# A change to a kernel

A Trainium2 kernel in raw Bass. Each change is traced through the code before it is run; then its result is given, and at the end why.

## The inputs

From the reference program:

~~~python
D_MODEL = 1024
BATCH = 1
SEQ = 256
DEPTH = 2
N_A_LAYERS = DEPTH // 2
N_B_LAYERS = DEPTH - N_A_LAYERS
CONV_WIDTH = 3
D_FF = 2816
N_HEADS = 8
QK_NOPE_DIM = 128
QK_ROPE_DIM = 64
V_HEAD_DIM = 128
Q_LORA_RANK = 512
KV_LORA_RANK = 256
ROPE_THETA = 10000.0
RMS_EPS = 1e-6
Q_BLOCK = 128
DEPTH_2 = 1
GRID_W = 64
CTX_LEN = 256
N_MIXERS = 3
EPS = 1e-6
D_FF_2 = 4 * D_MODEL
N_DIRS = 2
GLA_HEADS = 4
GLA_DK = D_MODEL // 2
GLA_DV = D_MODEL
GLA_HK = GLA_DK // GLA_HEADS
GLA_HV = GLA_DV // GLA_HEADS
GLA_IN = 2 * GLA_DK + 2 * GLA_DV
GLA_GATE_RANK = 16
GLA_TAU = 16.0
GLA_CHUNK = 64
MLSTM_HEADS = 4
MLSTM_INNER = 2 * D_MODEL
MLSTM_HD = MLSTM_INNER // MLSTM_HEADS
MLSTM_QKV_BLOCK = 4
MLSTM_N_BLOCKS = MLSTM_INNER // MLSTM_QKV_BLOCK
MLSTM_CONV = 4
MLSTM_CHUNK = 64
POOL_WINDOWS = (2, 4, 8, 16)
POOL_GROUP = D_MODEL // len(POOL_WINDOWS)
_drawn_inputs = setup_inputs
def setup_inputs(seed=0):
    out = dict(first_inputs(seed))
    for name, value in second_inputs(seed + 1).items():
        if name != "x":
            out[name + "_2"] = value
    return out
def setup_inputs(seed=0):
    import zlib
    import numpy as np
    out = dict(_drawn_inputs(seed))
    spreads = {}
    factors = {'b_mix_norm': 8.0,
     'b_q_norm': 8.0,
     'kv_in_norm': 8.0,
     'kv_norm': 8.0,
     'ffn_norm': 3.268,
     'final_norm': 2.715,
     'ada_b_2': 3.254,
     'norm1_g_2': 6.989,
     'norm2_g_2': 19.681,
     'gla_b_a_2': 6.241,
     'gla_g_head_2': 8.0,
     'final_g_2': 7.732}
    for name, (base, spread) in spreads.items():
        noise = np.random.default_rng([zlib.crc32(name.encode()), seed]).standard_normal(out[name].shape)
        drawn = base * np.exp(spread * noise) if base else spread * noise
        out[name] = jnp.asarray(drawn.astype(out[name].dtype))
    for name, factor in factors.items():
        out[name] = (out[name] * factor).astype(out[name].dtype)
    return out
~~~

## The kernel

This version passes the check below. Parts that the changes do not touch are left out, as marked.

~~~python
from contextlib import ExitStack, contextmanager
import numpy as np
import concourse.bass as bass
from concourse import mybir
F32 = mybir.dt.float32
F32R = mybir.dt.float32r
ALU = mybir.AluOpType
ACT = mybir.ActivationFunctionType
AX = mybir.AxisListType
P = 128
T = 256
D = 1024
DC = D // P
FF = 2816
FC = FF // P
HEADS = 8
HP = HEADS // 2
RQ = 512 // P
RK = 256 // P
GH = 4
CH = 64
# ... lines 22 to 25 left out
INV_TAU = 1.0 / 16.0
RING = 4
LEAD = 3
BLK = 8
# ... lines 30 to 34 left out
VEC = {}
# ... lines 36 to 49 left out
class Counts:
    def __init__(self, eng):
        self.eng, self.n, self.i, self.per, self.start = eng, {}, None, {}, {}
    def value(self, sem, extra=0):
        n = self.n.get(sem.name, 0) + extra
        if self.i is None or not self.per.get(sem.name):
# ... lines 56 to 62 left out
    def take(self, sem, by=1):
        self.n[sem.name] = self.n.get(sem.name, 0) + by
        self.eng.wait_ge(sem, self.value(sem))
    def sig(self, ins, sem, by=1):
        self.n[sem.name] = self.n.get(sem.name, 0) + by
        ins.then_inc(sem, by)
# ... lines 69 to 82 left out
def at(t, k):
    return t[:, k * T:(k + 1) * T] if isinstance(k, int) else t[:, bass.ds(k * T, T)]
def program(nc, stream, xT, ctxT, vec, cst, rot, wa1, wa2, ada, out):
    ctx = ExitStack()
    def sb(name, cols, dt=F32, stack=ctx, rows=P):
        return stack.enter_context(nc.sbuf_tensor(name, [rows, cols], dt))
    with ctx:
# ... lines 90 to 110 left out
        ck = sb("ck", GH * T, F32, stage)
        cval = sb("cval", 2 * D, F32, stage)
        kt = sb("kt", 2 * GH * P, F32, stage)
# ... lines 114 to 157 left out
        zhi = sb("zhi", DC * T, F32R, stage)
        zlo = sb("zlo", DC * T, F32R, stage)
        a32 = sb("a32", DC * T, F32, stage)
        gq = sb("gq", GH * T, F32, stage)
        gk = sb("gk", GH * T, F32, stage)
        gv = sb("gv", 2 * D, F32, stage)
        rsil = sb("rsil", DC * T, F32, stage)
        t1 = sb("t1", T, F32, stage, rows=32)
        za = sb("za", GH * T, F32, stage)
        zm = sb("zm", GH * T, F32, stage)
        pb = sb("pb", GH * (T + 1), F32, stage)
        one_t = sb("one_t", T, F32, stage)
        qd = [sb(f"qd{d}", GH * T, F32, stage) for d in range(2)]
        ki = [sb(f"ki{d}", GH * T, F32, stage) for d in range(2)]
        kw = [sb(f"kw{d}", GH * 2 * CH, F32, stage) for d in range(2)]
        qk = [sb(f"qk{d}", GH * T, F32, stage) for d in range(2)]
        qf = [sb(f"qf{d}", GH * T, F32, stage) for d in range(2)]
# ... lines 175 to 183 left out
        ps = [ctx.enter_context(nc.psum_tensor(f"ps{i}", [P, 512], F32)) for i in range(8)]
        STAT = ps[4]
        named = {}
        def ev(name):
            if name not in named:
                named[name] = ctx.enter_context(nc.semaphore(name))
            return named[name]
# ... lines 191 to 194 left out
        tile_read = ev("tile_read")
        xhi_ready = ev("xhi_ready")
        x_ready = ev("x_ready")
# ... lines 198 to 219 left out
        ones, ident = cst_of("ones"), cst_of("ident")
        block = ctx.enter_context(nc.Block())
        @block.sync
        def _(sp):
            def load_group(first, done):
                for j in range(RING):
                    if done is not None:
                        sp.wait_ge(lo_ready[j], done)
                    sp.dma_start(raw[:, j * D:(j + 1) * D], stream[first + j]).then_inc(raw_ready[j], 16)
# ... lines 229 to 242 left out
        def _(pool):
            c = Counts(pool)
            added = ev("ada_added")
            def weighted(b, scalar, acc):
                dst = ada_acc[:, acc * D:(acc + 1) * D]
# ... lines 248 to 251 left out
                c.sig(pool.tensor_tensor(dst, dst, ada_p[:, :], ALU.add), added)
                c.again(added)
            pool.wait_ge(ev("sc_ready"), 1)
            for s in range(6):
# ... lines 256 to 263 left out
                def two_rows(k, last):
                    for b in range(2):
# ... lines 266 to 269 left out
                        if not last:
                            pool.wait_ge(ev("sc_ready"), 1)
                            pool.dma_start(ada_w[:, b * D:(b + 1) * D], ada[k + (s * DC + b + 2)])\
                                .then_inc(ev(f"ada_ready{b}"), 16)
                with c.loop(DC // 2 - 1, {added: 4 * len(accs), ev("ada_ready0"): 16, ev("ada_ready1"): 16}) as i:
# ... lines 275 to 280 stand in the diff
            tile = [0]
            tiles_per = [0]
            def tile_free(n, lag):
                if c.i is not None:
                    pe.wait_ge(tile_read, c.i * tiles_per[0] + (n - lag + 1))
                elif n - lag + 1 > 0:
                    pe.wait_ge(tile_read, n - lag + 1)
            def slot_of_next_unit():
                u = c.n.get("unit", 0)
                pe.wait_ge(lo_ready[u % RING], c.slot_value(u))
                c.n["unit"] = u + 1
                return u % RING
            def units(n, K, hi, lo, sizes=(BLK,), lag=RING, chunks=None, then=None):
                blk = 0
                for j in range(n):
                    slot = slot_of_next_unit()
                    for b in range(sizes[j % len(sizes)]):
                        t, k = tile[0] + blk // K, blk % K
                        if k == 0:
                            tile_free(t, lag)
                        dst = ps[t % lag][:, 0:T]
                        w = slice(slot * D + b * P, slot * D + (b + 1) * P)
                        if chunks is not None and j == 0:
                            c.take(chunks)
                        pe.matmul(dst, whi[:, w], at(hi, k), start=(k == 0), stop=False)
                        pe.matmul(dst, whi[:, w], at(lo, k), start=False, stop=False)
                        last = pe.matmul(dst, wlo[:, w], at(hi, k), start=False, stop=(k == K - 1))
                        blk += 1
                    c.sig(last, pe_units)
                    if then is not None and j == 0:
                        then()
                tile[0] += blk // K
            def looped(times, n, K, hi, lo, sizes=(BLK,), lag=RING):
                t = tile[0]
                tiles_per[0] = sum(sizes[j % len(sizes)] for j in range(n)) // K
# ... lines 316 to 323 stand in the diff
                        for tk in range(2):
                            t = tile[0] + 2 * pair + tk
                            dst = ps[t % RING][:, :]
                            tok = slice(k * T + tk * P, k * T + (tk + 1) * P)
                            if first:
                                tile_free(t, RING)
                            pe.matmul(dst, hi[:, tok], whi[:, w], start=first, stop=False)
# ... lines 331 to 336 stand in the diff
            roots_besides = [0]
            def stat_of(pieces, width=T):
                c.n["root_ready"] = c.n.get("stat_ready", 0) + roots_besides[0]
                c.again(root_ready)
                for k, piece in enumerate(pieces):
                    last = pe.matmul(STAT[:, 0:width], ones, piece, start=(k == 0), stop=(k == len(pieces) - 1))
                c.sig(last, stat_ready)
# ... lines 344 to 346 left out
            def ada_sums(s, acc, at_col):
                pe.wait_ge(ev("ada_piece"), s + 1)
                for m in range(DC):
                    last = pe.matmul(ps[7][:, at_col * DC + m:at_col * DC + m + 1],
                                     ada_acc[:, acc * D + m * P:acc * D + (m + 1) * P], ones[:, 0:1],
                                     start=True, stop=True)
                last.then_inc(ev("ada_summed"), 1)
            pe.wait_ge(ev("tables"), 32)
            units(3 * DC, DC, xhi, xlo, chunks=x_ready, then=stat)
            units(DC, DC, yhi, ylo, chunks=y_ready)
            units(4, DC, xhi, xlo, chunks=x_ready, then=stat)
# ... lines 358 to 362 left out
            units(4, DC, xhi, xlo, chunks=x_ready, then=stat)
            units(4, DC, ohi, olo, chunks=x_ready)
# ... lines 365 to 375 left out
            def scores(hd):
# ... lines 377 to 379 left out
                for q in range(2):
# ... lines 381 to 384 left out
                    last = pe.matmul(o, qr[:, hd // 2 * T + q * P:hd // 2 * T + (q + 1) * P],
                                     kr[:, hd % 2 * T:hd % 2 * T + keys], start=False, stop=True)
                last.then_inc(ev("scores"), 1)
            def turn(hd):
# ... lines 389 to 391 left out
                for s in range(3):
                    o = hd % 3 * 3 * P + s * P
                    last = pe.transpose(ps[2 + hd % 2][:, s * P:(s + 1) * P], sm[:, o:o + P], ident)
                last.then_inc(ev("turned"), 1)
            x_before = c.n["x_ready"]
            def values(hd):
                pe.wait_ge(ev("turned_read"), hd + 1)
                if hd >= 2:
                    pe.wait_ge(x_ready, x_before + hd - 1)
# ... lines 401 to 417 left out
            units(4, DC, xhi, xlo, chunks=x_ready, then=stat)
# ... lines 419 to 423 left out
            def gate_in(n):
                for k in range(DC):
                    last = pe.matmul(ps[7][0:32, 0:T], wa1s[:, k * 32:(k + 1) * 32], at(a32, k),
                                     start=(k == 0), stop=(k == DC - 1))
                last.then_inc(ev("gate_in"), 1)
            def gate_out(n, d):
                i = 2 * n + d
                pe.wait_ge(ev("gate_in_read"), n + 1)
                if i:
                    pe.wait_ge(ev("gate_read"), i)
                for m in range(GH):
                    last = pe.matmul(ps[5 + m // 2][:, m % 2 * T:(m % 2 + 1) * T],
                                     wa2s[:, (d * GH + m) * P:(d * GH + m + 1) * P], t1[:, :], start=True, stop=True)
                last.then_inc(ev("gate_out"), 1)
# ... lines 438 to 441 left out
            units(8, DC, xhi, xlo, chunks=x_ready)
            gate_in(0)
            gate_out(0, 0)
# ... lines 445 to 475 stand in the diff
                dst = ps[n % 4]
                if n >= 4:
                    pe.wait_ge(ev("gla_masked"), n - 3)
                o = hd * T
                for b in range(2):
                    c0 = 2 * P * b
                    pe.matmul(dst[:, c0:c0 + P], ki[d][:, o + b * P:o + (b + 1) * P],
                              qd[d][:, o + b * P:o + (b + 1) * P], start=True, stop=True)
                    keys = kw[d][:, (hd * 2 + b) * CH:(hd * 2 + b + 1) * CH]
                    if d == 0:
                        pe.matmul(dst[0:CH, c0 + CH:c0 + P], keys, qd[d][:, o + b * P + CH:o + (b + 1) * P],
                                  start=True, stop=True)
                    else:
                        pe.matmul(dst[CH:P, c0:c0 + CH], keys, qd[d][:, o + b * P:o + b * P + CH],
                                  start=True, stop=True)
                k0, q0 = (o, o + P) if d == 0 else (o + P, o)
                pe.matmul(dst[:, P:2 * P], qk[d][:, k0:k0 + P], qk[d][:, q0:q0 + P], start=True, stop=True)\
                    .then_inc(ev("gla_scores"), 1)
            def gla_values(hd):
                pe.wait_ge(ev("gla_masked"), 2 * hd + 2)
# ... lines 496 to 498 left out
                for vc in range(2):
                    o = ps[5 + hd % 2][:, vc * T:(vc + 1) * T]
                    v = hd * T + vc * P
                    pe.matmul(o, state[:, v:v + P], at(qf[0], hd), start=True, stop=False)
                    pe.matmul(o, state[:, GH * T + v:GH * T + v + P], at(qf[1], hd), start=False, stop=False)
                    pe.matmul(o, gv[:, v:v + P], att[:, a0:a0 + T], start=False, stop=False)
                    pe.matmul(o, gv[:, D + v:D + v + P], att[:, a1 + P:a1 + 3 * P], start=False, stop=False)
                    pe.matmul(o[:, P:T], gv[:, D + v:D + v + P], att[:, a0 + T:a0 + 3 * P], start=False, stop=False)
                    last = pe.matmul(o[:, 0:P], gv[:, v:v + P], att[:, a1:a1 + P], start=False, stop=True)
# ... lines 508 to 513 stand in the diff
                if hd + 2 < GH:
                    gla_scores(2 * hd + 4)
# ... lines 516 to 519 left out
            units(DC, DC, zhi, zlo, chunks=y_ready)
            stat()
            units(4, DC, xhi, xlo, chunks=x_ready)
# ... lines 523 to 527 left out
        def _(act):
# ... lines 529 to 531 left out
            def hi(n=1):
                for _ in range(n):
                    u = c.n.get("hi_ready", 0)
                    if u >= UNITS:
                        return
                    s = u % RING
                    landed = 16 * (u // RING + 1)
                    if c.i is not None:
                        landed = c.i * (4 * c.per["hi_ready"]) + landed
                    act.wait_ge(raw_ready[s], landed)
                    if u >= RING:
                        act.wait_ge(pe_units, c.value(hi_ready, 1 - RING))
                    c.sig(act.activation(whi[:, s * D:(s + 1) * D], raw[:, s * D:(s + 1) * D], ACT.Copy), hi_ready)
# ... lines 545 to 557 left out
            def ffn_up(conv):
                base = VEC[conv][0]
                def steps(i, first):
                    for j in range(4):
# ... lines 562 to 576 left out
                        c.sig(act.activation(at(cv, j), U[:, j * (T + 2) + 2:(j + 1) * (T + 2)], ACT.Copy,
                                             scale=vt_col(i * 12 + (base + 3 * j + 2))), tap_ready)
# ... lines 579 to 587 left out
            def resid(units_per, gain, gained=None):
# ... lines 589 to 591 left out
                with c.loop(2, per) as i:
                    for m in range(4):
# ... lines 594 to 596 left out
                        if gain:
                            c.sig(act.activation(at(xhi, i * 4 + m), at(h, i * 4 + m), ACT.Copy,
                                                 scale=vt[:, bass.ds(i * 4 + (VEC[gain][0] + m), 1)]), xhi_ready)
# ... lines 600 to 603 left out
            act.activation(sc[:, :], vt[:, VEC["c"][0]:VEC["c"][0] + 16], ACT.Silu).then_inc(ev("sc_ready"), 1)
# ... lines 605 to 610 left out
            with c.loop(2, {hi_ready: 12, u_ready: 4, tap_ready: 4, y_f32: 4, yhi_ready: 4}) as i:
                for j in range(4):
# ... lines 613 to 615 left out
                    c.sig(act.activation(at(cv, j), U[:, j * (T + 2) + 2:(j + 1) * (T + 2)], ACT.Copy,
                                         scale=vt[:, bass.ds(i * 12 + (VEC["conv_mix"][0] + 3 * j + 2), 1)]), tap_ready)
                    hi()
# ... lines 619 to 621 left out
            c.n["tile_read"] = 3 * DC
# ... lines 623 to 627 left out
            for u in range(4):
                hi()
                for k in range(2 * u, 2 * u + 2):
                    c.sig(act.activation(at(ohi, k), at(h, k), ACT.Copy, scale=col("g_mix1", k)), xhi_ready)
            c.take(tile_read, 2)
            act.activation(ksq[:, :], kf[:, :], ACT.Square).then_inc(ev("kv_squares"), 1)
            hi(4)
# ... lines 635 to 639 left out
            act.activation(khi[:, :], kf[:, :], ACT.Copy).then_inc(ev("khi_ready"), 1)
            act.wait_ge(ev("q_normed"), 1)
# ... lines 642 to 648 stand in the diff
                    for q in range(2):
                        s0 = hd % 3 * 3 * P + q * P
                        s = sm[:, s0:s0 + (q + 1) * P]
                        last = act.activation(s, s, ACT.Exp, bias=mx[:, m0 + 2 + q:m0 + 3 + q],
                                              accum_out=mx[:, m0 + 4 + q:m0 + 5 + q])
                    last.then_inc(ev("exps"), 1)
                if 1 <= hd <= HEADS:
                    g = hd - 1
                    act.wait_ge(ev("turned"), g + 1)
                    if g >= 2:
# ... lines 659 to 677 stand in the diff
                                          bias=col("b_gate", i % 2 * GH + m))
                last.then_inc(ev("gate_abs"), 1)
                act.wait_ge(ev("gate_abs"), i + 1)
                act.activation(za[:, :], za[:, :], ACT.Exp, scale=-1.0).then_inc(ev("gate_exp"), 1)
                act.wait_ge(ev("gate_exp"), i + 1)
# ... lines 683 to 702 stand in the diff
            modulated(xhi)
            hi(8)
# ... lines 705 to 737 stand in the diff
                sqrt_stat(2 * P)
                for vc in range(2):
                    c.take(y_f32)
                    c.sig(act.activation(at(zhi, 2 * hd + vc), at(rsil, 2 * hd + vc), ACT.Copy), yhi_ready)
            resid(1, None)
            sqrt_stat(D)
            modulated(xhi)
            c.n["pe_units"] = UNITS - 2 * MC
            with c.loop(MC // 4, {hi_ready: 4, pe_units: 4, tile_read: 4, y_f32: 4, yhi_ready: 4}) as i:
# ... lines 747 to 750 left out
                for j in range(4):
                    hi()
                    c.take(pe_units)
                    c.sig(act.activation(at(mr, j), ps[j][:, 0:T], ACT.Relu), tile_read)
# ... lines 755 to 757 left out
            def mlp_down(first):
                for m in range(2):
                    hi(4)
                    c.take(tile_read)
                    square(h, first + m, m)
# ... lines 763 to 767 left out
        def _(dve):
            c = Counts(dve)
            tile = [0]
            def lo(n=1):
                for _ in range(n):
                    u = c.n.get("unit", 0)
                    if u >= UNITS:
                        return
                    w = slice(u % RING * D, (u % RING + 1) * D)
                    c.take(hi_ready)
                    dve.tensor_tensor(wlo[:, w], raw[:, w], whi[:, w], ALU.subtract).then_inc(lo_ready[u % RING], 1)
                    c.n["unit"] = u + 1
# ... lines 780 to 782 left out
            def result(n_units, width=T):
                if n_units:
                    c.take(pe_units, n_units)
                tile[0] += 1
                return ps[(tile[0] - 1) % RING][:, 0:width]
# ... lines 788 to 837 left out
                with c.loop(FC // 2 - 1, {hi_ready: 4, "unit": 4, pe_units: 4, tile_read: 4, tap_ready: 4,
                                          conv_ready: 4, sil_ready: 2, y_f32: 2, yhi_ready: 2, y_ready: 2,
                                          seq_dve: 4}) as i:
# ... lines 841 to 847 left out
            def resid(units_per, gain, gate=None, gained=False):
# ... lines 849 to 851 left out
                per = {hi_ready: n, "unit": n, pe_units: n, tile_read: 4, sq_ready: squares, ssum_ready: squares}
                if gain:
                    per |= {xhi_ready: 4, x_ready: 4}
                with c.loop(2, per) as i:
# ... lines 856 to 863 left out
                    for m in range(4):
                        lo(units_per)
                        r, hm = result(units_per), at(h, i * 4 + m)
                        if gate is None:
                            ins = dve.tensor_tensor(hm, r, hm, ALU.add)
                        else:
                            ins = dve.scalar_tensor_tensor(out=hm, in0=r, scalar=mod[:, bass.ds(i * 4 + (gate + m), 1)],
# ... lines 871 to 884 left out
            with c.loop(2, {hi_ready: 12, "unit": 12, pe_units: 12, tile_read: 12, u_ready: 4, tap_ready: 4,
                            y_f32: 4, yhi_ready: 4, y_ready: 4, seq_dve: 8}) as i:
# ... lines 887 to 910 left out
            for u in range(4):
# ... lines 912 to 916 left out
                dst = at(kf, u) if u < RK else at(rt, u - RK)
# ... lines 918 to 928 left out
            for k in range(RK):
                last = dve.scalar_tensor_tensor(out=at(kf, k), in0=at(kf, k), scalar=col("g_kv", k), in1=rk[:, :],
                                                op0=ALU.mult, op1=ALU.mult)
            last.then_inc(ev("kv_normed"), 1)
            dve.wait_ge(ev("khi_ready"), 1)
            dve.tensor_tensor(klo[:, :], kf[:, :], khi[:, :], ALU.subtract).then_inc(ev("kv_latent"), 1)
            reciprocal_root(rq)
            for k in range(RQ):
                last = dve.scalar_tensor_tensor(out=at(cf, k), in0=at(cf, k), scalar=col("g_q", k), in1=rq[:, :],
                                                op0=ALU.mult, op1=ALU.mult)
            last.then_inc(ev("q_normed"), 1)
            dve.wait_ge(ev("chi_ready"), 1)
            dve.tensor_tensor(clo[:, :], cf[:, :], chi[:, :], ALU.subtract).then_inc(ev("q_latent"), 1)
            for u in range(2):
                lo()
                for m in range(4):
                    c.sig(dve.tensor_copy(at(kn, 4 * u + m), result(m == 0)), tile_read)
            lo(2)
            for n in range(2):
                for tk in range(2):
                    c.sig(dve.tensor_copy(vv[:, tk * D + n * 512:tk * D + (n + 1) * 512],
                                          result(2 if n + tk == 0 else 0, 512)), tile_read)
            for u in range(4):
                lo()
                for m in range(2):
                    c.sig(dve.tensor_scalar(at(qn, 2 * u + m), result(m == 0), QK_SCALE, None, ALU.mult), tile_read)
            for u in range(4):
                lo()
                for m in range(2):
                    c.sig(dve.tensor_scalar(at(rt, m), result(m == 0), QK_SCALE, None, ALU.mult), tile_read)
                c.again(tile_read)
                dve.tensor_tensor(at(rt, 2), at(rt, 0), rot_of("cos_q"), ALU.mult)
# ... lines 961 to 967 stand in the diff
                    if hd >= 3:
                        dve.wait_ge(ev("turned"), hd - 2)
                    dve.tensor_tensor(sm[:, s0:s0 + 3 * P], ps[hd % 2][:, 0:3 * P], rot_of("mask_s"), ALU.add)\
                        .then_inc(ev("masked"), 1)
                    dve.wait_ge(ev("masked"), hd + 1)
                    dve.tensor_reduce(mx[:, m0:m0 + 1], sm[:, s0:s0 + P], AX.X, ALU.max)
                    link(dve.tensor_reduce(mx[:, m0 + 1:m0 + 2], sm[:, s0 + P:s0 + 3 * P], AX.X, ALU.max))
                    dve.tensor_scalar(mx[:, m0 + 2:m0 + 4], mx[:, m0:m0 + 2], -1.0, None, ALU.mult)\
                        .then_inc(ev("negmax"), 1)
                if 1 <= hd <= HEADS:
                    g = hd - 1
                    s0, m0 = g % 3 * 3 * P, g % 3 * 8
                    dve.wait_ge(ev("exps"), g + 1)
                    link(dve.reciprocal(mx[:, m0 + 6:m0 + 8], mx[:, m0 + 4:m0 + 6]))
# ... lines 982 to 989 stand in the diff
            reciprocal_root(rstd)
            pads = U[:, :].rearrange("p (j t) -> p j t", t=T + 2)[:, :, 0:2]
# ... lines 992 to 998 stand in the diff
                                                       in1=rstd[:, :], op0=ALU.mult, op1=ALU.mult), seq_dve)
                    if 1 <= k <= DC:
                        c.again(seq_dve, 1 if k < DC else 0)
                        c.sig(dve.tensor_scalar(at(a32, k - 1), at(a32, k - 1), mod[:, s0 + k - 1:s0 + k], None, ALU.add),
                              a_ready)
                    if k >= 2:
# ... lines 1005 to 1010 stand in the diff
                v = by_head(pb, T + 1)[:, :, first:first + step * (n - 1) + 1:step]
                return v.unsqueeze(3).to_broadcast([P, GH, n, width])
            def one_border(first):
# ... lines 1014 to 1019 stand in the diff
                last.then_inc(ev("gate_read"), 1)
                dve.wait_ge(ev("gate_read"), i + 1)
                dve.wait_ge(ev("gate_ln"), i + 1)
                link(dve.tensor_tensor(zm[:, :], zm[:, :], za[:, :], ALU.subtract))
                for m in range(GH):
# ... lines 1025 to 1059 stand in the diff
            link(dve.tensor_tensor(mod[:, 48:64], ps[7][:, 48:64], vt[:, b_ada:b_ada + 16], ALU.add))
            for n, (scale, gain) in enumerate(((8, "g_n1"), (32, "g_n2"), (56, "g_n1"))):
                link(dve.scalar_tensor_tensor(out=gmod[:, n * DC:(n + 1) * DC], in0=mod[:, scale:scale + DC], scalar=1.0,
# ... lines 1063 to 1066 left out
            for k in range(DC):
                ins = dve.scalar_tensor_tensor(out=at(h, k), in0=at(h, k), scalar=col("g_fin1", k), in1=rstd[:, :],
                                               op0=ALU.mult, op1=ALU.mult)
            link(ins)
            reciprocal_root(rstd)
            modulated(h, 0, 0, xlo)
            dve.memset(one_t[:, :], 1.0)
            link(dve.memset(pb[:, :], 0.0))
            for m in range(GH):
                lo()
                c.sig(dve.tensor_scalar(at(gq, m), result(1), GLA_SCALE, None, ALU.mult), tile_read)
            for m in range(GH):
                lo()
                c.sig(dve.tensor_copy(at(gk, m), result(1)), tile_read)
# ... lines 1081 to 1123 stand in the diff
                        dve.wait_ge(ev("state_out"), 1)
                    dve.tensor_copy(kt[:, tk * GH * P:(tk + 1) * GH * P], ps[7][:, :]).then_inc(ev("ctx_turned_read"), 1)
# ... lines 1126 to 1131 stand in the diff
                    dve.wait_ge(ev("gla_out"), n // 2 - 1)
                dve.tensor_tensor(att[:, n % 4 * 3 * P:(n % 4 + 1) * 3 * P], ps[n % 4][:, 0:3 * P],
# ... lines 1134 to 1139 stand in the diff
                    gla_mask(2 * hd + 5)
                reciprocal_root(rstd)
                for vc in range(2):
                    k = 2 * hd + vc
                    tmp = at(zm, vc)
                    ins = dve.scalar_tensor_tensor(out=tmp, in0=ps[5 + hd % 2][:, vc * T:(vc + 1) * T],
                                                   scalar=col("g_head", k), in1=rstd[:, :], op0=ALU.mult, op1=ALU.mult)
                    if vc == 1:
                        ins.then_inc(ev("gla_read"), 1)
# ... lines 1149 to 1155 stand in the diff
                    c.take(yhi_ready)
                    c.sig(dve.tensor_tensor(at(zlo, k), at(rsil, k), at(zhi, k), ALU.subtract), y_ready)
            resid(1, None, gate=2 * DC)
            reciprocal_root(rstd)
            modulated(h, DC, 3 * DC, xlo)
            with c.loop(MC // 4, {hi_ready: 4, "unit": 4, tile_read: 4, y_f32: 4, yhi_ready: 4,
                                  y_ready: 4}) as i:
                def inner_lo(j):
                    c.take(yhi_ready)
                    c.sig(dve.tensor_tensor(at(mlo, i * 4 + j), at(ms, j), at(mhi, i * 4 + j), ALU.subtract), y_ready)
                for j in range(4):
# ... lines 1167 to 1170 left out
                    lo()
# ... lines 1172 to 1174 left out
            def mlp_down(first):
                for m in range(2):
                    lo(4)
                    c.take(pe_units, 4)
                    hm = at(h, first + m)
                    c.sig(dve.scalar_tensor_tensor(out=hm, in0=ps[m][:, 0:T],
                                                   scalar=mod[:, 5 * DC + first + m:5 * DC + first + m + 1]
                                                   if isinstance(first, int) else mod[:, bass.ds(first + (5 * DC + m), 1)],
                                                   in1=hm, op0=ALU.mult, op1=ALU.add), tile_read)
                    add_square(m)
            with c.loop(DC // 2 - 1, {hi_ready: 8, "unit": 8, pe_units: 8, tile_read: 2, sq_ready: 2,
                                      ssum_ready: 2}) as i:
# ... lines 1187 to 1196 left out
def tiles(w, order=None, pad=0):
    K, M = w.shape[0] // P, w.shape[1] // P
# ... lines 1199 to 1204 left out
def wide(w):
    K, M = w.shape[0] // P, w.shape[1] // 512
    return w.reshape(K, P, M, 4, P).transpose(2, 0, 3, 1, 4).reshape(-1, P, P)
def lay_out(a):
# ... lines 1209 to 1221 left out
    parts = [
# ... lines 1223 to 1275 left out
~~~

## The check

Each version is built for the chip and then run in the instruction-level simulator with its race detector on. The run must end, and the outputs must be finite and agree with the reference within bounds. A version can fail by a data race, a semaphore race, a deadlock, NaN or inf, wrong values, a read of memory that it has not written, or a refusal by the build. The simulator fills memory that was never written with NaN and refuses most reads of bytes that still belong to an earlier tile.

## Change 1, to the kernel above

~~~diff
--- before.py
+++ after.py
@@ -275,6 +275,24 @@
                     two_rows(i * 2, False)
                 two_rows(DC - 2, True)
                 pool.engine_nop().then_inc(ev("ada_piece"), 1)
+            def by_head(t):
+                return t[:, :].rearrange("p (m t) -> p m t", t=T)
+            def times(t, factor):
+                return pool.tensor_tensor(t, t, factor, ALU.mult)
+            for d in range(2):
+                n = 4 * d
+                pool.wait_ge(ev("factors"), n + 1)
+                times(qd[d][:, :], gq[:, :])
+                times(ki[d][:, :], gk[:, :])
+                pool.wait_ge(ev("factors"), n + 2)
+                first, second = (gk, gq) if d == 0 else (gq, gk)
+                times(by_head(qk[d])[:, :, 0:P], by_head(first)[:, :, 0:P])
+                times(by_head(qk[d])[:, :, P:T], by_head(second)[:, :, P:T])
+                pool.wait_ge(ev("factors"), n + 3)
+                times(kw[d][:, :].rearrange("p (m c t) -> p m c t", m=GH, c=2),
+                      gk[:, :].rearrange("p (m c t) -> p m c t", m=GH, c=4)[:, :, d::2, :])
+                pool.wait_ge(ev("factors"), n + 4)
+                times(qf[d][:, :], gq[:, :]).then_inc(ev("decayed"), 1)
         @block.tensor
         def _(pe):
             c = Counts(pe)
@@ -316,8 +334,8 @@
                 with c.loop(times, {"unit": n, pe_units: n}):
                     units(n, K, hi, lo, sizes, lag)
                 tile[0] = t + times * tiles_per[0]
-            def moving(parts, hi, lo):
-                for unit in parts:
+            def moving(parts, hi, lo, then=None):
+                for j, unit in enumerate(parts):
                     slot = slot_of_next_unit()
                     for half, (k, pair, first, final) in enumerate(unit):
                         w = slice(slot * D + half * 512, slot * D + (half + 1) * 512)
@@ -331,6 +349,8 @@
                             pe.matmul(dst, lo[:, tok], whi[:, w], start=False, stop=False)
                             last = pe.matmul(dst, hi[:, tok], wlo[:, w], start=False, stop=final)
                     c.sig(last, pe_units)
+                    if then is not None and j == 2:
+                        then()
                 tile[0] += 4
             V_PARTS = [[(2 * j % DC + b, j // 4, 2 * j % DC + b == 0, 2 * j % DC + b == DC - 1) for b in range(2)]
                        for j in range(8)]
@@ -445,31 +465,12 @@
             moving(V_PARTS, xhi, xlo)
             stat()
             units(8, DC, xhi, xlo)
-            c.take(x_ready, 8)
-            units(4, DC, zhi, zlo)
             gate_out(0, 1)
+            units(4, DC, zhi, zlo, chunks=x_ready)
             gate_in(1)
-            moving(V_PARTS, zhi, zlo)
-            for d in range(2):
-                gate_out(1, d)
+            moving(V_PARTS, zhi, zlo, lambda: gate_out(1, 0))
+            gate_out(1, 1)
             pe.wait_ge(tile_read, tile[0])
-            for d in range(2):
-                pe.wait_ge(ev("ctx_decayed"), d + 1)
-                for tk in range(2):
-                    if 2 * d + tk:
-                        pe.wait_ge(ev("ctx_turned_read"), 2 * d + tk)
-                    for m in range(GH):
-                        o = (d * GH + m) * T + tk * P
-                        last = pe.transpose(ps[7][:, m * P:(m + 1) * P], a32[:, o:o + P], ident)
-                    last.then_inc(ev("ctx_turned"), 1)
-                pe.wait_ge(ev("ctx_turned_read"), 2 * d + 2)
-                for m in range(GH):
-                    dst = ps[2 * d + m // 2][:, m % 2 * T:(m % 2 + 1) * T]
-                    for tk in range(2):
-                        last = pe.matmul(dst, kt[:, (tk * GH + m) * P:(tk * GH + m + 1) * P],
-                                         cval[:, tk * D + m * T:tk * D + (m + 1) * T], start=(tk == 0), stop=(tk == 1))
-                last.then_inc(ev("state_out"), 1)
-            pe.wait_ge(ev("state_read"), 2)
             pe.wait_ge(ev("decayed"), 2)
             def gla_scores(n):
                 hd, d = n // 2, n % 2
@@ -508,6 +509,24 @@
                 last.then_inc(ev("gla_out"), 1)
             for n in range(4):
                 gla_scores(n)
+            for d in range(2):
+                pe.wait_ge(ev("ctx_decayed"), d + 1)
+                pe.wait_ge(ev("gla_masked"), 4)
+                for tk in range(2):
+                    if 2 * d + tk:
+                        pe.wait_ge(ev("ctx_turned_read"), 2 * d + tk)
+                    for m in range(GH):
+                        o = (d * GH + m) * T + tk * P
+                        last = pe.transpose(ps[7][:, m * P:(m + 1) * P], a32[:, o:o + P], ident)
+                    last.then_inc(ev("ctx_turned"), 1)
+                pe.wait_ge(ev("ctx_turned_read"), 2 * d + 2)
+                for m in range(GH):
+                    dst = ps[2 * d + m // 2][:, m % 2 * T:(m % 2 + 1) * T]
+                    for tk in range(2):
+                        last = pe.matmul(dst, kt[:, (tk * GH + m) * P:(tk * GH + m + 1) * P],
+                                         cval[:, tk * D + m * T:tk * D + (m + 1) * T], start=(tk == 0), stop=(tk == 1))
+                last.then_inc(ev("state_out"), 1)
+            pe.wait_ge(ev("state_read"), 2)
             for hd in range(GH + 1):
                 if hd < GH:
                     gla_values(hd)
@@ -642,7 +661,7 @@
             act.activation(chi[:, :], cf[:, :], ACT.Copy).then_inc(ev("chi_ready"), 1)
             hi(12)
             c.n["tile_read"] += 8 + 4 + 16
-            for hd in range(HEADS + 2):
+            for hd in range(HEADS + 3):
                 if hd < HEADS:
                     act.wait_ge(ev("negmax"), hd + 1)
                     m0 = hd % 3 * 8
@@ -659,19 +678,23 @@
                         act.wait_ge(ev("head_out"), g - 1)
                     act.activation(pt[:, g % 2 * 3 * P:(g % 2 + 1) * 3 * P], ps[2 + g % 2][:, 0:3 * P], ACT.Copy)\
                         .then_inc(ev("turned_read"), 1)
-                if hd >= 2:
-                    g = hd - 2
+                if hd >= 3:
+                    g = hd - 3
                     act.wait_ge(ev("head_out"), g + 1)
                     c.sig(act.activation(at(ohi, g), ps[5 + g % 2][:, 0:T], ACT.Copy), xhi_ready)
             resid(1, "g_ffn1")
             sqrt_stat(D)
             ffn_up("conv1")
             resid(3, None, "g_fin1")
-            def modulated(dst):
+            def modulated(dst, beside=False):
                 for k in range(DC):
+                    if beside and k % 2:
+                        hi()
                     c.take(a_ready)
                     c.sig(act.activation(at(dst, k), at(a32, k), ACT.Copy), xhi_ready)
             def log_gate(i):
+                if i in (1, 2):
+                    act.wait_ge(ev("factors"), 4 * i)
                 act.wait_ge(ev("gate_out"), i + 1)
                 for m in range(GH):
                     last = act.activation(at(za, m), ps[5 + m // 2][:, m % 2 * T:(m % 2 + 1) * T], ACT.Abs,
@@ -683,20 +706,20 @@
                 act.activation(za[:, :], za[:, :], ACT.Ln, bias=1.0).then_inc(ev("gate_ln"), 1)
             def by_head(t, w=T):
                 return t[:, :].rearrange("p (m t) -> p m t", t=w)
-            def decays(d):
+            def decays(d, part):
                 s = INV_TAU if d == 0 else -INV_TAU
-                n = 4 * d
-                act.wait_ge(ev("expo"), n + 1)
-                act.activation(qd[d][:, :], za[:, :], ACT.Exp, scale=s)
-                act.activation(ki[d][:, :], za[:, :], ACT.Exp, scale=-s).then_inc(ev("factors"), 1)
-                act.wait_ge(ev("expo"), n + 2)
-                act.activation(by_head(qk[d])[:, :, 0:P], by_head(zm)[:, :, 0:P], ACT.Exp, scale=-INV_TAU)
-                act.activation(by_head(qk[d])[:, :, P:T], by_head(zm)[:, :, P:T], ACT.Exp, scale=INV_TAU)\
-                    .then_inc(ev("factors"), 1)
-                act.wait_ge(ev("expo"), n + 3)
-                act.activation(kw[d][:, :], za[:, 0:GH * 2 * CH], ACT.Exp, scale=-s).then_inc(ev("factors"), 1)
-                act.wait_ge(ev("expo"), n + 4)
-                act.activation(qf[d][:, :], zm[:, :], ACT.Exp, scale=s).then_inc(ev("factors"), 1)
+                act.wait_ge(ev("expo"), 4 * d + part + 1)
+                if part == 0:
+                    act.activation(qd[d][:, :], za[:, :], ACT.Exp, scale=s)
+                    last = act.activation(ki[d][:, :], za[:, :], ACT.Exp, scale=-s)
+                elif part == 1:
+                    act.activation(by_head(qk[d])[:, :, 0:P], by_head(zm)[:, :, 0:P], ACT.Exp, scale=-INV_TAU)
+                    last = act.activation(by_head(qk[d])[:, :, P:T], by_head(zm)[:, :, P:T], ACT.Exp, scale=INV_TAU)
+                elif part == 2:
+                    last = act.activation(kw[d][:, :], za[:, 0:GH * 2 * CH], ACT.Exp, scale=-s)
+                else:
+                    last = act.activation(qf[d][:, :], zm[:, :], ACT.Exp, scale=s)
+                last.then_inc(ev("factors"), 1)
             sqrt_stat(D)
             act.wait_ge(ev("var_ready"), 1)
             c.sig(act.activation(root[:, :], at(sq, 0), ACT.Sqrt, scale=1.0 / D, bias=EPS), root_ready)
@@ -705,33 +728,40 @@
             c.take(tile_read, 8)
             act.wait_ge(ev("gate_in"), 1)
             act.dma_start(a32[:, :], ctxT).then_inc(ev("ctx_loaded"), 16)
+            hi(2)
             log_gate(0)
-            hi(4)
+            hi(2)
             act.wait_ge(ev("ctx_loaded"), 16)
             for k in range(DC):
+                if k % 2 == 0:
+                    hi()
                 square(a32, k, k)
-            hi(4)
             sqrt_stat(D)
-            modulated(zhi)
-            c.take(tile_read, 4)
-            for m in range(DC):
+            modulated(zhi, True)
+            c.n["tile_read"] += 4
+            for m in range(4, DC):
                 hi()
-                c.take(tile_read)
-                act.activation(at(rsil, m), at(rsil, m), ACT.Silu).then_inc(ev("rsil_ready"), 1)
-            decays(0)
-            hi(4)
+                decays(0, m - 4)
+            hi(2)
             log_gate(1)
-            hi(4)
-            decays(1)
-            hi(4)
-            c.take(tile_read, 8)
-            for d in range(2):
-                if d:
-                    act.wait_ge(ev("factors"), 8 + d)
-                log_gate(2 + d)
+            hi(2)
+            for part in range(4):
+                hi()
+                decays(1, part)
+            hi()
+            log_gate(2)
+            hi(2)
+            def ctx_factors(d):
                 act.wait_ge(ev("expo"), 9 + d)
-                act.activation(a32[:, d * GH * T:(d + 1) * GH * T], za[:, :], ACT.Exp, scale=-INV_TAU if d == 0 else INV_TAU)\
-                    .then_inc(ev("factors"), 1)
+                act.activation(a32[:, d * GH * T:(d + 1) * GH * T], za[:, :], ACT.Exp,
+                               scale=-INV_TAU if d == 0 else INV_TAU).then_inc(ev("factors"), 1)
+            ctx_factors(0)
+            hi()
+            act.wait_ge(ev("factors"), 9)
+            log_gate(3)
+            ctx_factors(1)
+            c.take(tile_read, 16)
+            act.activation(rsil[:, :], rsil[:, :], ACT.Silu).then_inc(ev("rsil_ready"), 1)
             for hd in range(GH):
                 act.wait_ge(ev("gla_out"), hd + 1)
                 act.activation(osq[:, :], ps[5 + hd % 2][:, :], ACT.Square).then_inc(ev("gla_squares"), 1)
@@ -961,7 +991,7 @@
                 link(dve.tensor_tensor(at(rt, 3), at(rt, 1), rot_of("sin_q"), ALU.mult))
                 dve.tensor_tensor(at(qr, u), at(rt, 2), at(rt, 3), ALU.add).then_inc(ev("queries"), 1)
                 dve.wait_ge(ev("queries"), u + 1)
-            for hd in range(HEADS + 2):
+            for hd in range(HEADS + 3):
                 if hd < HEADS:
                     s0, m0 = hd % 3 * 3 * P, hd % 3 * 8
                     dve.wait_ge(ev("scores"), hd + 1)
@@ -982,8 +1012,8 @@
                     dve.tensor_scalar(sm[:, s0:s0 + P], sm[:, s0:s0 + P], mx[:, m0 + 6:m0 + 7], None, ALU.mult)
                     dve.tensor_scalar(sm[:, s0 + P:s0 + 3 * P], sm[:, s0 + P:s0 + 3 * P], mx[:, m0 + 7:m0 + 8], None,
                                       ALU.mult).then_inc(ev("weights"), 1)
-                if hd >= 2:
-                    g = hd - 2
+                if hd >= 3:
+                    g = hd - 3
                     c.take(xhi_ready)
                     c.sig(dve.tensor_tensor(at(olo, g), ps[5 + g % 2][:, 0:T], at(ohi, g), ALU.subtract), x_ready)
             resid(1, "g_ffn1")
@@ -992,7 +1022,7 @@
             link(dve.memset(pads, 0.0))
             ffn_up("conv1")
             resid(3, None, gained=True)
-            def modulated(src, g0, s0, lo_dst):
+            def modulated(src, g0, s0, lo_dst, beside=False):
                 for k in range(DC + 2):
                     if k < DC:
                         c.sig(dve.scalar_tensor_tensor(out=at(a32, k), in0=at(src, k), scalar=gmod[:, g0 + k:g0 + k + 1],
@@ -1005,6 +1035,8 @@
                         c.take(xhi_ready)
                         c.sig(dve.tensor_tensor(at(lo_dst, k - 2), at(a32, k - 2), at(xhi if lo_dst is xlo else zhi, k - 2),
                                                 ALU.subtract), x_ready)
+                    if beside and k % 2 == 0 and k >= 2:
+                        lo()
             def by_head(t, w=T):
                 return t[:, :].rearrange("p (m t) -> p m t", t=w)
             def border(first, step, n, width):
@@ -1014,6 +1046,8 @@
                 return by_head(pb, T + 1)[:, :, first:first + 1].to_broadcast([P, GH, T])
             def log_decay(i, bank0=5):
                 dve.wait_ge(ev("gate_abs"), i + 1)
+                if i in (1, 2):
+                    dve.wait_ge(ev("factors"), 4 * i)
                 for m in range(GH):
                     last = dve.tensor_scalar(at(zm, m), ps[bank0 + m // 2][:, m % 2 * T:(m % 2 + 1) * T],
                                              col("b_gate", i % 2 * GH + m), 0.0, ALU.add, ALU.min)
@@ -1025,35 +1059,24 @@
                     last = dve.tensor_tensor_scan(out=pb[:, m * (T + 1) + 1:(m + 1) * (T + 1)], data0=one_t[:, :],
                                                   data1=at(zm, m), initial=0.0, op0=ALU.mult, op1=ALU.add)
                 link(last)
-            def chunks(t, n, w):
+            def chunks(t, n):
                 return t.rearrange("p (m c t) -> p m c t", m=GH, c=n)
-            def decays(d):
-                n = 4 * d
+            def decays(d, part):
                 sums = by_head(pb, T + 1)[:, :, 1 - d:T + 1 - d]
                 by_chunk = sums.rearrange("p m (c t) -> p m c t", t=CH)
-                dve.tensor_tensor(chunks(za[:, :], 4, CH), by_chunk, border(CH * d, CH, 4, CH), ALU.subtract)\
-                    .then_inc(ev("expo"), 1)
-                dve.tensor_tensor(by_head(zm), sums, one_border(P), ALU.subtract)\
-                    .then_inc(ev("expo"), 1)
-                dve.wait_ge(ev("factors"), n + 1)
-                dve.tensor_tensor(chunks(za[:, 0:GH * 2 * CH], 2, CH), by_chunk[:, :, d::2, :],
-                                  border(CH, P, 2, CH), ALU.subtract).then_inc(ev("expo"), 1)
-                dve.tensor_tensor(qd[d][:, :], qd[d][:, :], gq[:, :], ALU.mult)
-                dve.tensor_tensor(ki[d][:, :], ki[d][:, :], gk[:, :], ALU.mult)
-                dve.wait_ge(ev("factors"), n + 2)
-                if d == 0:
-                    dve.tensor_copy(by_head(zm), sums).then_inc(ev("expo"), 1)
+                if part == 0:
+                    ins = dve.tensor_tensor(chunks(za[:, :], 4), by_chunk, border(CH * d, CH, 4, CH), ALU.subtract)
+                elif part == 1:
+                    ins = dve.tensor_tensor(by_head(zm), sums, one_border(P), ALU.subtract)
+                elif part == 2:
+                    dve.wait_ge(ev("factors"), 4 * d + 1)
+                    ins = dve.tensor_tensor(chunks(za[:, 0:GH * 2 * CH], 2), by_chunk[:, :, d::2, :],
+                                            border(CH, P, 2, CH), ALU.subtract)
                 else:
-                    dve.tensor_tensor(by_head(zm), sums, one_border(T),
-                                      ALU.subtract).then_inc(ev("expo"), 1)
-                first, second = (gk, gq) if d == 0 else (gq, gk)
-                dve.tensor_tensor(by_head(qk[d])[:, :, 0:P], by_head(qk[d])[:, :, 0:P], by_head(first)[:, :, 0:P], ALU.mult)
-                dve.tensor_tensor(by_head(qk[d])[:, :, P:T], by_head(qk[d])[:, :, P:T], by_head(second)[:, :, P:T], ALU.mult)
-                dve.wait_ge(ev("factors"), n + 3)
-                dve.tensor_tensor(chunks(kw[d][:, :], 2, CH), chunks(kw[d][:, :], 2, CH),
-                                  chunks(gk[:, :], 4, CH)[:, :, d::2, :], ALU.mult)
-                dve.wait_ge(ev("factors"), n + 4)
-                dve.tensor_tensor(qf[d][:, :], qf[d][:, :], gq[:, :], ALU.mult).then_inc(ev("decayed"), 1)
+                    dve.wait_ge(ev("factors"), 4 * d + 2)
+                    ins = (dve.tensor_copy(by_head(zm), sums) if d == 0 else
+                           dve.tensor_tensor(by_head(zm), sums, one_border(T), ALU.subtract))
+                ins.then_inc(ev("expo"), 1)
             dve.wait_ge(ev("ada_summed"), 8)
             b_ada = VEC["b_ada"][0]
             dve.tensor_tensor(mod[:, 0:48], ps[7][:, 0:48], vt[:, b_ada:b_ada + 48], ALU.add)
@@ -1081,43 +1104,47 @@
             dve.wait_ge(ev("gate_in"), 1)
             dve.tensor_copy(t1[:, :], ps[7][0:32, 0:T]).then_inc(ev("gate_in_read"), 1)
             clear_sum()
-            lo(4)
+            lo(2)
             log_decay(0)
+            lo(2)
             for k in range(DC):
+                if k % 2 == 0:
+                    lo()
                 add_square(k)
-            lo(4)
             for n in range(2):
                 for tk in range(2):
                     c.sig(dve.tensor_copy(gv[:, tk * D + n * 512:tk * D + (n + 1) * 512],
                                           result(8 if n + tk == 0 else 0, 512)), tile_read)
             reciprocal_root(rstd)
-            modulated(a32, 2 * DC, 6 * DC, zlo)
+            modulated(a32, 2 * DC, 6 * DC, zlo, True)
             for m in range(DC):
+                c.sig(dve.tensor_copy(at(rsil, m), result(1)), tile_read)
+                if m >= 4:
+                    lo()
+                    decays(0, m - 4)
+            for m in range(GH):
+                c.sig(dve.tensor_copy(at(ck, m), result(1)), tile_read)
                 lo()
-                c.sig(dve.tensor_copy(at(rsil, m), result(1)), tile_read)
-            decays(0)
-            for m in range(GH):
-                lo()
-                c.sig(dve.tensor_copy(at(ck, m), result(1)), tile_read)
-            log_decay(1)
+                if m == 1:
+                    log_decay(1)
             dve.wait_ge(ev("gate_in"), 2)
             dve.wait_ge(ev("gate_out"), 2)
             dve.tensor_copy(t1[:, :], ps[7][0:32, 0:T]).then_inc(ev("gate_in_read"), 1)
-            lo(4)
-            decays(1)
-            lo(4)
-            for n in range(2):
-                for tk in range(2):
-                    c.sig(dve.tensor_copy(cval[:, tk * D + n * 512:tk * D + (n + 1) * 512],
-                                          result(8 if n + tk == 0 else 0, 512)), tile_read)
-            for d in range(2):
+            for part in range(4):
+                lo()
+                decays(1, part)
+            lo()
+            def ctx_exponents(d):
                 log_decay(2 + d)
                 sums = by_head(pb, T + 1)[:, :, 1 - d:T + 1 - d]
                 dve.tensor_tensor(by_head(za), sums, one_border(T if d == 0 else 0),
                                   ALU.subtract).then_inc(ev("expo"), 1)
+            def ctx_keys(d):
                 w = slice(d * GH * T, (d + 1) * GH * T)
                 dve.wait_ge(ev("factors"), 9 + d)
                 dve.tensor_tensor(a32[:, w], a32[:, w], ck[:, :], ALU.mult).then_inc(ev("ctx_decayed"), 1)
+            def ctx_state(d):
+                w = slice(d * GH * T, (d + 1) * GH * T)
                 for tk in range(2):
                     dve.wait_ge(ev("ctx_turned"), 2 * d + tk + 1)
                     if d:
@@ -1126,6 +1153,14 @@
                 dve.wait_ge(ev("state_out"), d + 1)
                 dve.tensor_copy(state[:, w.start:w.start + 512], ps[2 * d][:, :])
                 dve.tensor_copy(state[:, w.start + 512:w.stop], ps[2 * d + 1][:, :]).then_inc(ev("state_read"), 1)
+            ctx_exponents(0)
+            lo(3)
+            ctx_keys(0)
+            for n in range(2):
+                for tk in range(2):
+                    c.sig(dve.tensor_copy(cval[:, tk * D + n * 512:tk * D + (n + 1) * 512],
+                                          result(8 if n + tk == 0 else 0, 512)), tile_read)
+            ctx_exponents(1)
             def gla_mask(n):
                 dve.wait_ge(ev("gla_scores"), n + 1)
                 if n >= 4:
@@ -1134,6 +1169,9 @@
                                   cst_of("mask_b" if n % 2 else "mask_f"), ALU.mult).then_inc(ev("gla_masked"), 1)
             for n in range(4):
                 gla_mask(n)
+            ctx_keys(1)
+            ctx_state(0)
+            ctx_state(1)
             for hd in range(GH):
                 if hd + 2 < GH:
                     gla_mask(2 * hd + 4)
@@ -1149,7 +1187,7 @@
                         dve.wait_ge(ev("gla_read"), hd + 1)
                     else:
                         link(ins)
-                    dve.wait_ge(ev("rsil_ready"), k + 1)
+                    dve.wait_ge(ev("rsil_ready"), 1)
                     c.sig(dve.tensor_tensor(at(rsil, k), at(rsil, k), tmp, ALU.mult), y_f32)
                 for vc in range(2):
                     k = 2 * hd + vc
~~~

### Trace

1. The hunks in order.
 - Pool gains in-place products on qd, ki, qk, kw and qf, with waits on `factors` and an increment of `decayed`.
 - `moving` gains `then`, called after its third unit.
 - PE: gate_out(0,1) moves before the zhi units, gate_out(1,0) moves into `moving`, and the context-state block (ps[7], ps[0..3], kt, cval) moves behind the first four gla_scores.
 - ACT and DVE: the head loops run to HEADS + 3, with the ohi/olo step three heads behind.
 - ACT: `hi` calls are spread out, `decays` is split into parts, ctx_factors is split out, and there is one Silu over rsil.
 - DVE: `lo` calls are spread out, the products are removed, the context work is split into three functions, and the wait becomes `rsil_ready` 1.

2. Pool operands. All are F32 in SBUF, with no PSUM. The kw product has three free dims on both sides: [4,2,64], with gk stepped `d::2`. Pool already issues `pool.tensor_tensor(dst, dst, ada_p[:, :], ALU.add)`. Each product reads and writes the same partitions, and no product reads another's result. The Trainium skill's warning in the GPSIMD reference concerns one core reading what a different core wrote, which an elementwise in-place op does not do.

3. Who orders the Pool inputs? qd and ki are written by ACT part 0, and the increment to `factors` 4d+1 is on the ki instruction. qk gives 4d+2, kw 4d+3 and qf 4d+4. Pool waits n+1 to n+4 with n = 0 and 4, so each count matches. gq and gk come from DVE with eight tile_read increments, and ACT's `c.take(tile_read, 8)` precedes every `factors`, so Pool inherits that order. PE reads after `decayed` 2, which is on the last Pool product of d=1. Each core does its share of the instructions in turn and completion needs all eight, so the earlier products are covered.

4. za and zm between ACT and DVE.
 - Part 0 (DVE) writes za after log_decay(0) has waited `gate_ln` and linked its subtraction. Part 1 writes zm after the linked scan.
 - Part 2 overwrites za only after `factors` 4d+1, when ACT has read it. Part 3 overwrites zm after 4d+2.
 - Can log_gate(1) overwrite za too soon? It waits `factors` 4, which also follows `expo` 4. log_gate(2) waits 8, and log_gate(3) follows the explicit wait for 9.
 - log_decay(1) and log_decay(2) write zm and wait 4 and 8, after ACT's part 3 read. For i=3 ACT has not read zm since 8. pb is DVE's own.

5. Stream counts. Number the units gq/gk 0-7, gv 8-15, rsil 16-23, ck 24-27, cval 28-35. ACT's additions are 2+2+4+4+4+2+2+4+1+2+1 = 28. DVE's are 2+2+4+4+4+4+4+1+3 = 28. The old total was 28 on each. ACT's tile_read count gains 4, then 16; the old one gained 4, 8, 8. Both agree.

6. Does the interleaving deadlock? The initial lead is in a part left out; LEAD = 3 is taken, so units up to 10 are ready. hi(u) needs unit u-4 finished.
 - hi 11,12 need 7,8. PE reaches 8 after gate_out(0,0), which needs only DVE's t1 copy.
 - hi 13,14 need 9,10. log_gate(0) waits for nothing from DVE beyond that copy.
 - Squares: hi 15..18 need 11..14, and lo 11..14 precede add_square. PE's stat comes after 15, whose lo is before add_square(0).
 - modulated: ACT at k=1,3,5,7 makes 19..22, needing 15..18. lo 15..18 are done and the four banks are freed by the gv copies. DVE takes lo 19 at k=2, and ACT's hi 19 at k=1 precedes only chunk 1. At k=8 lo 22 needs ACT past chunk 6, whose a_ready came at DVE k=7.
 - rsil m=4..7: lo 23..26 need PE 19..22, and the rsil copies free the banks. Parts 2 and 3 wait on `factors` 1 and 2, which ACT gives from `expo` 1 and 2.

7. The second half of the stream.
 - Before unit 24 PE does gate_out(0,1), which waits `gate_in_read` 1 and `gate_read` 1; both are long given. Unit 24 then takes x_ready once per block, eight in all as before.
 - hi 27,28 need 23,24. log_gate(1) needs gate_out 2, already issued. DVE reaches log_decay(1) after lo 28. hi 29,30 need 25,26.
 - DVE then waits `gate_in` 2 (after unit 27, lo done) and `gate_out` 2, so t1 is not overwritten under its reader.
 - hi 31..34 need 27..30. gate_out(1,0) comes after unit 30 signals and needs `gate_in_read` 2 and `gate_read` 2, both earlier in DVE's order.
 - hi 35 needs 31. log_gate(2) needs gate_out 3. hi 36,37 need 32,33; hi 38 needs 34 and lo 32..35 are done.
 - DVE's lo(3) includes 38, which ACT makes after ctx_factors(0), needing `expo` 9, which DVE has given. gate_out(1,1) needs `gate_read` 3 from log_decay(2). No cycle.

8. PSUM in this stretch. gate_out uses ps[5] and ps[6], while the open V groups use ps[0..3] and STAT is ps[4], so no `start` clears another group's bank. Each rewrite of ps[5], ps[6] waits `gate_read`, and log_decay follows ACT's Abs through `gate_abs`. gate_in(1) into ps[7] follows gate_out(0,1)'s wait for `gate_in_read` 1.

9. The moved context state. gla_scores(0..3) write ps[0..3] after `pe.wait_ge(tile_read, tile[0])`. The states reuse these banks; `pe.wait_ge(ev("gla_masked"), 4)` puts DVE's reads first. For the next writer, gla_scores(4), `state_read` 2 is waited before the hd loop. DVE's order is mask 0..3, ctx_keys(1), ctx_state(0), ctx_state(1). PE's d=0 needs `ctx_decayed` 1 from before the masks and d=1 needs 2, so both arrive. kt for d=1 is written after `state_out` 1. ps[7] is guarded by `gate_in_read` 2 and `ctx_turned_read`.

10. a32 halves. ctx_factors(0) writes the first half after ACT has waited gate_out 3, and gate_in(1) precedes that in PE order. ctx_factors(1) writes the second half while PE may transpose the first; the columns 0:1024 and 1024:2048 are disjoint. `factors` reaches 10, matching `9 + d`.

11. rsil. `c.take(tile_read, 16)` covers all copies, and Silu then gives one increment; DVE waits 1. The old k+1 would now hang, but the diff changes it. tmp in zm follows all ACT reads of zm.

12. Attention. The PE head loop is partly left out. values(g) waits for olo(g-2), now in DVE iteration g+1. That iteration needs scores(g+1), turned(g-2) and exps(g), and ACT there needs head_out g-1 and turned g+1. All precede values(g) wherever scores run at least one head ahead, which the printed two-bank and three-slot layout suggests. The eight increments of x_ready remain, and ps[5 + g % 2] stays guarded by x_ready.

13. Is att, now written before kt and state, a buffer of its own? Its allocation is left out. ck, cval and kt have their own allocations, so the printed lines show no overlap.

14. Weighing. No fault was found in counts, banks, reuse or waiting order. The riskiest new access is the state matmuls into ps[0..3] behind the scores, closed by `pe.wait_ge(ev("gla_masked"), 4)` and by `state_read` 2. The remaining doubt lies in the left-out head loop. The forecast is a pass.

Verdict before the run: it passes the check (chance of passing: 86 in 100).

### Result

The version passed the check.

## Why change 1 passed

A near version deadlocked:

~~~text
DeadlockException: Deadlock detected!
simulate(): machine quiescent with 30 timeline(s) still parked — deadlock:
  core 0 I-4004: parked on SemWait { wait: SyncWait { sync_type: semaphore, id: 108, ant_name: Some("lo_ready3"), wait_mode: sem_ge_imm, wait_value: Some(54), wait_reg: None }, receive_overhead_ns: 12 }
  core 0 I-6580: parked on SemWait { wait: SyncWait { sync_type: semaphore, id: 125, ant_name: Some("a_ready"), wait_mode: sem_ge_imm, wait_value: Some(9), wait_reg: None }, receive_overhead_ns: 8 }
[cut]
~~~

From that version to this one:

~~~diff
--- before.py
+++ after.py
@@ -1025,6 +1025,4 @@
             def modulated(src, g0, s0, lo_dst, beside=False):
                 for k in range(DC + 2):
-                    if beside and k % 2 and k < DC:
-                        lo()
                     if k < DC:
                         c.sig(dve.scalar_tensor_tensor(out=at(a32, k), in0=at(src, k), scalar=gmod[:, g0 + k:g0 + k + 1],
@@ -1038,4 +1036,6 @@
                         c.sig(dve.tensor_tensor(at(lo_dst, k - 2), at(a32, k - 2), at(xhi if lo_dst is xlo else zhi, k - 2),
                                                 ALU.subtract), x_ready)
+                    if beside and k % 2 == 0 and k >= 2:
+                        lo()
             def by_head(t, w=T):
                 return t[:, :].rearrange("p (m t) -> p m t", t=w)
~~~

The easiest place to break is the handshake in `modulated(a32, 2 * DC, 6 * DC, zlo, True)`. ACT calls `hi()` at odd k, before `c.take(a_ready)`. Its first such call, at k=1, therefore follows chunk 0's take at k=0. DVE signals chunk 0's `a_ready` only at its own k=1.

In the near version DVE called `lo()` at the top of k=1. That `lo()` waited for a weight unit which ACT issues only after chunk 0, while chunk 0's `a_ready` stood behind it in DVE's order.

The message fits. The first `modulated` gives eight `a_ready`, so the parked wait for 9 is chunk 0 of this call. The `lo_ready3` wait for 54 is likely PE waiting for the unit that this `lo()` should have made. DVE's own wait is not among the lines shown.

The passing code has `if beside and k % 2 == 0 and k >= 2: lo()` at the end of the trip. At k=2 chunks 0 and 1 are already signalled, so ACT can reach its `hi()`. At k=8 all eight are signalled. The four calls match ACT's k=1, 3, 5, 7.

The rule comes from the code: each engine issues in order, so a wait must not stand before an increment that its partner needs before it can satisfy that wait.

On a chip. No chip run of this version is shown, and a pass in the simulator leaves that open.

The trace in hindsight. The forecast was right. Step 6 decided it: "ACT's hi 19 at k=1 precedes only chunk 1" and its k=8 check place the first and the last `lo()` behind the `a_ready` that ACT needs. It did not spell out that chunk 0's signal at DVE k=1 precedes the first `lo()`.

The totals of 28 per engine and 20 for `tile_read` recount correctly. 

Step 6 took the unit lead from `LEAD = 3` with its use left out. Step 12 guessed that scores run ahead, and step 13 relied on an allocation not printed. The pass settles these three doubts for the simulator's run.

To carry over. When weight staging is interleaved into a chunk-by-chunk handshake between two in-order engines, list both engines' waits and signals for the first and last trips, and check that no staging wait stands before the signal its partner needs to reach the matching staging step.
